# A change to a kernel

A Trainium2 kernel in raw Bass. Each change is traced through the code before it is run; then its result is given, and at the end why.

## The inputs

From the reference program:

~~~python
D_MODEL = 1024
BATCH = 1
SEQ = 512
DEPTH = 1
DEC_BATCH = 8
DEC_SEQ = 4
PAST_LEN = 4096
PAGE_SIZE = 128
H_A = 4
DV_A = D_MODEL // H_A
DK_A = DV_A // 2
CHUNK = 64
F_BIAS_LO = 3.0
F_BIAS_HI = 6.0
V_DIM = 128
H_B = D_MODEL // V_DIM
NOPE_DIM = 128
ROPE_DIM = 64
Q_LORA = 256
KV_LORA = 128
ROPE_THETA = 10000.0
Q_BLOCK = 128
SM_SCALE = (NOPE_DIM + ROPE_DIM) ** -0.5
D_FF = 2816
EPS = 1e-6
POOL_NUM = 5
POOL_DEN = 4
IN_SPLITS = (H_A * DK_A, H_A * DK_A, H_A * DV_A, H_A, H_A, H_A * DV_A, Q_LORA, KV_LORA, ROPE_DIM, D_MODEL, D_MODEL)
IN_COLS = 2 * H_A * DK_A + 2 * H_A * DV_A + 2 * H_A + Q_LORA + KV_LORA + ROPE_DIM + 2 * D_MODEL
kernel_name = "mlstm_mla_macaron_sandwich_step"
~~~

The reference program's inputs, by name, type and shape:

~~~text
x_prompt: float32 [1, 512, 1024]
x_sample: float32 [8, 4, 1024]
cache_kv_latent: float32 [1, 320, 128, 128]
cache_k_rope: float32 [1, 320, 128, 64]
state_mlstm_C: float32 [1, 8, 4, 256, 128]
state_mlstm_n: float32 [1, 8, 4, 128]
state_mlstm_m: float32 [1, 8, 4]
page_table: int32 [8, 32]
norm_ffn1_pre: float32 [1, 1024]
norm_ffn1_post: float32 [1, 1024]
w_ffn1_gu: float32 [1, 1024, 5632]
w_ffn1_down: float32 [1, 2816, 1024]
norm_mix_pre: float32 [1, 1024]
norm_mix_post: float32 [1, 1024]
w_in: float32 [1, 1024, 5576]
b_gates: float32 [1, 8]
w_uq: float32 [1, 256, 1536]
norm_q_lat: float32 [1, 256]
norm_kv_lat: float32 [1, 128]
w_uk: float32 [1, 128, 8, 128]
w_uv: float32 [1, 128, 8, 128]
norm_mlstm_h: float32 [1, 1024]
w_out: float32 [1, 1024, 1024]
norm_ffn2_pre: float32 [1, 1024]
norm_ffn2_post: float32 [1, 1024]
w_ffn2_gu: float32 [1, 1024, 5632]
w_ffn2_down: float32 [1, 2816, 1024]
~~~

## The kernel

This version passes the check below. Parts that the changes do not touch are left out, as marked.

~~~python
from contextlib import ExitStack
import concourse.bass as bass
from concourse import mybir
F32 = mybir.dt.float32
F32R = mybir.dt.float32r
I32 = mybir.dt.int32
ACT = mybir.ActivationFunctionType
ALU = mybir.AluOpType
AX = mybir.AxisListType
P = 128
D = 1024
KD = D // P
SEQ = 512
NB, TS = 8, 4
NS = NB * TS
T = SEQ + NS
HT = T // 2
FF = 2816
KF = FF // P
HA, DK, DV = 4, 128, 256
HB = 8
ROPE = 64
PAST, PAGE = 4096, 128
NPG = PAST // PAGE
NG = NB // 4
NCH = NPG // 4
EPS = 1e-6
SM = float(128 + ROPE) ** -0.5
DKS = float(DK) ** -0.5
NEG = -1e30
NT = SEQ // P
HT_T = HB * TS
SBUF_START, SBUF_END = 16512, 229344
UNIT = 11 * P
STAGE = {}
# ... lines 36 to 41 left out
ORDER = list(STAGE)
UNITS = _u
V_F1PRE, V_F1POST, V_MPRE, V_MPOST, V_F2PRE, V_F2POST, V_HN = (8 * i for i in range(7))
V_CQ, V_CKV, V_BI, V_BF = 56, 58, 59, 60
NV = 61
K_ID, K_PERM, K_MT, K_MQ, K_COS, K_SIN, K_BM, K_SMQ, K_SEL, K_SMT, K_OH = (
    0, 128, 256, 384, 512, 512 + T, 512 + 2 * T, 768 + 2 * T, 832 + 2 * T, 1344 + 2 * T, 1376 + 2 * T)
NK = K_OH + NB
class Ring:
    def __init__(self, banks):
        self.banks, self.n, self.at = banks, 0, {}
    def plan(self, names, trips=1):
        names = list(names)
        assert trips == 1 or len(names) % 2 == 0
        for k, name in enumerate(names):
            assert name not in self.at
            self.at[name] = (self.n + k, len(names))
        self.n += len(names) * trips
    def index(self, name, trip):
        first, per = self.at[name]
        return first + per * trip if isinstance(trip, int) else trip * per + first
    def bank(self, name):
        return self.banks[self.at[name][0] % 2]
    def earlier(self, name, trip=0):
        k = self.index(name, trip)
        return None if isinstance(k, int) and k < 2 else k - 1
    def filled(self, name, trip=0):
        return self.index(name, trip) + 1
    def taken(self, name, trip=0):
        return self.index(name, trip) + 1
def layer(nc, xT, w_gu1, w_dn1, w_in, w_out, w_gu2, w_dn2, w_pair, w_uv, vecs_d, consts_d, c0, m0_d, pages_d,
          lat_t, rope_t, lat, yT, ckv_out, kr_out, pC_out, pm_out, sC_out, sm_out):
    x_mid = nc.dram_tensor("x_mid", (P, KD, T), F32, kind="Internal").ap()
    weights = {"gu1": w_gu1, "dn1": w_dn1, "in": w_in, "out": w_out, "gu2": w_gu2, "dn2": w_dn2}
    with ExitStack() as ctx:
        def sem(name):
            return ctx.enter_context(nc.semaphore(name))
        cursor = [SBUF_START]
        def size(shape):
            n = 4
            for s in shape[1:]:
                n *= s
            return (n + 31) // 32 * 32
        def at(name, shape, where, dt=F32):
            assert where + size(shape) <= SBUF_END, (name, where + size(shape) - SBUF_END)
            return nc.alloc_sbuf_tensor_at(name, shape, dt, offset=where)
        def put(name, shape, dt=F32):
            t = at(name, shape, cursor[0], dt)
            cursor[0] += size(shape)
            return t
# ... lines 92 to 94 left out
        GT_AT = cursor[0]
        gt = put("gt", [P, 2, T])
        SG_AT = cursor[0]
# ... lines 98 to 108 left out
        X_AT = cursor[0]
        xhi = put("x_hi", [P, KD, T], F32R)
        XL_AT = cursor[0]
        xlo = put("x_lo", [P, KD, T], F32R)
        y_ffn = at("y_ffn", [P, KD, T], XL_AT)
        Z_AT = cursor[0]
# ... lines 115 to 117 left out
        cursor[0] = Z_AT
        qk = put("qk", [P, 2 * HA, T])
        V_AT = cursor[0]
# ... lines 121 to 125 left out
        krT = put("krT", [P, T])
        L_AT = cursor[0]
# ... lines 128 to 135 left out
        PT_AT = cursor[0]
# ... lines 137 to 150 left out
        cursor[0] = X_AT
        vtok = put("vtok", [P, NT + 1, HA, 257])
        ckvtok = put("ckvtok", [P, NT + 1, P])
        consts = put("consts", [P, NK])
        assert cursor[0] <= Z_AT, cursor[0] - Z_AT
        olat = at("olat", [P, HB, T], Z_AT)
        y_mix = at("y_mix", [P, KD, T], V_AT)
        kt = at("kt", [P, 4, SEQ], V_AT)
        vt = at("vt", [P, 4, SEQ], V_AT + 4 * 4 * SEQ)
        pr = at("pr", [P, NT, SEQ], V_AT)
        prT = at("prT", [P, 2, SEQ], V_AT + 4 * 4 * SEQ)
        cursor[0] = L_AT
        s_all = [put("s0", [P, PAST + NS]), at("s1", [P, PAST + NS], X_AT)]
        ktr = put("ktr", [ROPE, 4, SEQ])
        PAIR_END = cursor[0]
        qlat_s = put("qlat_s", [P, NB, HT_T])
        qrope_s = put("qrope_s", [ROPE, NB, HT_T])
        ptab = put("ptab", [1, NB * NPG], I32)
        sst = put("sst", [P, 32])
        pnn = put("pnn", [P, NS])
        ptnn = put("ptnn", [NS, P])
        wuv = put("wuv", [P, HB * P])
        cursor[0] = L_AT
# ... lines 174 to 177 left out
        qr = put("qr", [P, T])
# ... lines 179 to 183 left out
        acc = [ctx.enter_context(nc.psum_tensor(f"acc{i}", [P, 2, 512], F32)) for i in range(2)]
        A = Ring([ctx.enter_context(nc.psum_tensor(f"bank_a{i}", [P, 512], F32)) for i in range(2)])
        V = Ring([ctx.enter_context(nc.psum_tensor(f"bank_v{i}", [P, 512], F32)) for i in range(2)])
# ... lines 187 to 226 left out
        st_landed, st_out = [sem(f"st_landed{i}") for i in range(2)], [sem(f"st_out{i}") for i in range(2)]
        small_out = sem("small_out")
        mlstm_out = sem("mlstm_out")
        pair_landed, qr_ready, qs_done = sem("pair_landed"), sem("qr_ready"), sem("qs_done")
        mx_ready, ex_ready, inv_ready, pr_ready = sem("mx_ready"), sem("ex_ready"), sem("inv_ready"), sem("pr_ready")
        ptab_landed, wuv_landed = sem("ptab_landed"), sem("wuv_landed")
        kt_landed, vt_landed = [sem(f"kt_landed{j}") for j in range(4)], [sem(f"vt_landed{j}") for j in range(4)]
        kt_used, vt_used = sem("kt_used"), sem("vt_used")
        smx_ready, sex_ready, pn_ready, pnn_ready, so_read = (
            sem("smx_ready"), sem("sex_ready"), sem("pn_ready"), sem("pnn_ready"), sem("so_read"))
        mg_ready = sem("mg_ready")
        ident, perm = consts[:, K_ID:K_ID + P], consts[:, K_PERM:K_PERM + P]
        mask_st, mask_qk = consts[:, K_MT:K_MT + P], consts[:, K_MQ:K_MQ + P]
# ... lines 240 to 244 left out
        NORM = dict(f1pre=0, f1post=1, mpre=2, mpost=3, f2pre=4, f2post=5)
        def f32(ap):
            return ap.bitcast(F32)
        def halves(ap):
            return ap.rearrange("p (a t) -> p a t", a=2)
        def one(ap, i):
            return ap[bass.ds(i, 1)].rearrange("a p n -> (a p) n")
        def trips(eng, n, body):
            body(0)
            with eng.Fori(1, n - 1) as i:
                body(i)
            body(n - 1)
        def col(t, i, n=1):
            if isinstance(i, int):
                return t[:, i, :]
            return t[:, bass.ds(i, 1), :].rearrange("p a t -> p (a t)")
        block = ctx.enter_context(nc.Block())
        @block.sync
        def _(sp):
            sp.dma_start(x[:], xT).then_inc(in_landed, 16)
            sp.dma_start(vecs[:], vecs_d).then_inc(in_landed, 16)
            def weight_units(name, u, n):
                first, _, tiles, _, _ = STAGE[name]
                for j in range(n):
                    if not isinstance(u, int) or first + u + j >= 2:
                        sp.wait_ge(w_split, u + (first + j - 1))
                    src = weights[name][u + j] if isinstance(u, int) else one(weights[name], u + j)
                    sp.dma_start(raw[:, j % 2, 0:tiles * P], src).then_inc(w_landed[j % 2], 16)
            def weight_stage(name, start=0):
                n = STAGE[name][1]
                if start:
                    weight_units(name, start, 4 - start)
                elif name == "gu1":
                    weight_units(name, 0, 4)
                lo = 1 if start or name == "gu1" else 0
                with sp.Fori(lo, n // 4) as i:
                    weight_units(name, 4 * i, 4)
# ... lines 282 to 295 left out
            sp.wait_ge(lat_ready, 1)
            sp.dma_start(ckv_out, ckvT[:]).then_inc(small_out, 16)
            sp.dma_start(kr_out, krT[0:ROPE, :]).then_inc(small_out, 16)
            sp.wait_ge(row_sums, 1)
            sp.dma_start(pm_out, sml[0:4, 49:50]).then_inc(small_out, 16)
            sp.dma_start(sm_out, sml[0:4, 56:64]).then_inc(small_out, 16)
            for h in range(HA):
                sp.wait_ge(v_read, V.taken(f"u{h}{NB - 1}"))
                sp.dma_start(sC_out[h], st[:, h % 2, :]).then_inc(st_out[h % 2], 16)
                if h + 2 < HA:
                    sp.wait_ge(st_out[h % 2], 16 * (h // 2 + 1))
                    sp.dma_start(st[:, h % 2, :], c0[h + 2]).then_inc(st_landed[h % 2], 16)
            sp.dma_start(pC_out, pC[:]).then_inc(small_out, 16)
            sp.wait_ge(small_out, 16 * 5)
            for s in range(2):
                sp.wait_ge(st_out[s], 32)
            sp.wait_ge(mlstm_out, 1)
            sp.dma_start(ptab[:], pages_d).then_inc(ptab_landed, 16)
            sp.dma_start(wuv[:], w_uv).then_inc(wuv_landed, 16)
            sp.dma_start(wp[:], w_pair[0]).then_inc(pair_landed, 16)
            with sp.Fori(1, HB // 2) as hp:
                sp.wait_ge(a_ready, A.filled("ql11", hp + -1))
                sp.dma_start(wp[:], one(w_pair, hp)).then_inc(pair_landed, 16)
            sp.wait_ge(ptab_landed, 16)
            sp.wait_ge(v_read, V.taken("o1", HB // 2 - 1))
            sp.wait_ge(qs_done, HB)
            def keys(g, c):
                for j in range(4):
                    if not (g == 0 and isinstance(c, int)):
                        if j < 3:
                            sp.wait_ge(kt_used, c * 3 + (3 * NCH * g + j - 2))
                        else:
                            sp.wait_ge(a_ready, c + A.index(f"S{g}0", 0))
                    for q in range(4):
                        p = sp.value_load(ptab[0:1, bass.ds(c * 4 + ((4 * g + j) * NPG + q), 1)] if not isinstance(c, int)
                                          else ptab[0:1, (4 * g + j) * NPG + q:(4 * g + j) * NPG + q + 1],
                                          min_val=0, max_val=lat.shape[0] - 1)
                        sp.dma_start(kt[:, j, q * PAGE:(q + 1) * PAGE], one(lat_t, p)).then_inc(kt_landed[j], 16)
                        sp.dma_start(ktr[:, j, q * PAGE:(q + 1) * PAGE], one(rope_t, p)).then_inc(kt_landed[j], 16)
            def values(g, c):
                for j in range(4):
                    if not (g == 0 and isinstance(c, int)):
                        sp.wait_ge(vt_used, c * 4 + (4 * NCH * g + j - 3))
                    for q in range(4):
                        p = sp.value_load(ptab[0:1, bass.ds(c * 4 + ((4 * g + j) * NPG + q), 1)] if not isinstance(c, int)
                                          else ptab[0:1, (4 * g + j) * NPG + q:(4 * g + j) * NPG + q + 1],
                                          min_val=0, max_val=lat.shape[0] - 1)
                        sp.dma_start(vt[:, j, q * PAGE:(q + 1) * PAGE], one(lat, p)).then_inc(vt_landed[j], 16)
            for load in (keys, values):
                load(0, 0)
                with sp.Fori(1, NCH) as c:
                    load(0, c)
                with sp.Fori(0, NCH) as c:
                    load(1, c)
            weight_stage("out", 2)
            sp.wait_ge(x_split, 3 * KD)
            sp.dma_start(x[:], x_mid).then_inc(x_back, 16)
            weight_stage("gu2")
            weight_stage("dn2")
            sp.wait_ge(x_new, 3 * KD)
            sp.dma_start(yT, x[:]).then_inc(x_out, 16)
            sp.wait_ge(x_out, 16)
        @block.tensor
        def _(pe):
            def bank_a(name, trip=0):
                if A.earlier(name, trip) is not None:
                    pe.wait_ge(a_read, A.earlier(name, trip))
                return A.bank(name)
            def bank_v(name, trip=0):
                if V.earlier(name, trip) is not None:
                    pe.wait_ge(v_read, V.earlier(name, trip))
                return V.bank(name)
            def unit(U, slot, G, pair, hi, lo, tiles, first, last, ready=None, ready_at=0):
                pe.wait_ge(w_split, U + 1)
                if first and (not isinstance(G, int) or G >= 2):
# ... lines 371 to 381 left out
            def sum_squares(norm):
                pe.wait_ge(sq_added, KD * (NORM[norm] + 1))
                for a in range(2):
                    b = bank_a(f"{norm}{a}")
                    nc.tensor.matmul(b[:, 0:HT], ones[:], accq[:, a * HT:(a + 1) * HT],
                                     start=True, stop=True).then_inc(a_ready, 1)
            def dense(name, norm, x_at):
                u0, n, _, g0, _ = STAGE[name]
                def body(i):
                    for j in range(4):
                        start = isinstance(i, int) and i == 0 and j == 0
                        unit(4 * i + (u0 + j), j % 2, 4 * i + (g0 + j), j % 2, xhi, xlo, range(KD), True, True,
                             x_split if start else None, x_at)
                        if start and norm:
                            sum_squares(norm)
# ... lines 397 to 401 left out
            def down(name, h_at):
                u0, n, _, g0, _ = STAGE[name]
                def body(i):
                    for j in range(4):
                        start = isinstance(i, int) and i == 0 and j < 2
                        unit(4 * i + (u0 + j), j % 2, 2 * i + (g0 + j // 2), j // 2, hhi, hlo,
                             range(11 * (j % 2), 11 * (j % 2) + 11), j % 2 == 0, j % 2 == 1,
                             h_ready if start else None, h_at + 11 * (j % 2))
                trips(pe, n // 4, body)
            def blocks(b, srcs):
                at_col = 0
                for src in srcs:
                    r, c = src.shape
                    ins = nc.tensor.transpose(b[0:c, at_col:at_col + r], src, ident[0:r, 0:r])
                    at_col += r
                return ins
            def tiles_of(t):
                return [t[:, i * P:(i + 1) * P] for i in range(NT)]
# ... lines 420 to 425 left out
            for a in range(2):
                nc.tensor.matmul(bank_a(f"lat{a}")[:, 0:HT], ones[:], sq[:, 0, a * HT:(a + 1) * HT],
                                 start=True, stop=True).then_inc(a_ready, 1)
            pe.wait_ge(lat_sq, 3)
            for a in range(2):
                b = bank_a(f"latq{a}")
                nc.tensor.matmul(b[:, 0:HT], ones[:], sq[:, 1, a * HT:(a + 1) * HT], start=True, stop=False)
                nc.tensor.matmul(b[:, 0:HT], ones[:], sg[:, 0, a * HT:(a + 1) * HT],
                                 start=False, stop=True).then_inc(a_ready, 1)
            pe.wait_ge(c_landed, 32)
            for a in range(2):
                nc.tensor.matmul(bank_v(f"kr{a}")[0:ROPE, 0:HT], perm[0:ROPE, 0:ROPE],
                                 kraw[0:ROPE, a * HT:(a + 1) * HT], start=True, stop=True).then_inc(v_ready, 1)
            for v in range(2 * HA):
                blocks(bank_a(f"v{v}"), tiles_of(vT[:, v, :])).then_inc(a_ready, 1)
# ... lines 441 to 452 left out
            for h in range(HA):
                nc.tensor.matmul(bank_a(f"bm{h}")[:, 0:SEQ], sel[:, h, :], rows2[:, 0:SEQ],
                                 start=True, stop=True).then_inc(a_ready, 1)
                b = bank_a(f"bs{h}")
                nc.tensor.matmul(b[:, 0:NS], sel[:, h, :], rows2[:, SEQ:T], start=True, stop=True)
                nc.tensor.matmul(b[:, NS:72], sel[:, h, :], sml[0:4, 0:40], start=True, stop=True).then_inc(a_ready, 1)
                blocks(bank_a(f"kt{h}"), tiles_of(qk[:, HA + h, :])).then_inc(a_ready, 1)
                nc.tensor.transpose(bank_a(f"kts{h}")[0:NS, 0:P], qk[:, HA + h, SEQ:T], ident).then_inc(a_ready, 1)
                for j in range(NT):
                    nc.tensor.matmul(bank_v(f"s{h}{j}")[:, 0:SEQ - j * P], qk[:, HA + h, j * P:(j + 1) * P],
                                     qk[:, h, j * P:SEQ], start=True, stop=True).then_inc(v_ready, 1)
                nc.tensor.matmul(bank_v(f"ss{h}")[0:NS, 0:NS], qk[:, HA + h, SEQ:T], qk[:, h, SEQ:T],
                                 start=True, stop=True).then_inc(v_ready, 1)
                for i in range(NT):
                    pe.wait_ge(v_read, V.taken(f"s{h}{i}"))
# ... lines 468 to 480 left out
                ins.then_inc(v_ready, 1)
                pe.wait_ge(a_read, A.taken(f"kt{h}"))
                b = bank_v(f"pc{h}")
                for i in range(NT):
# ... lines 485 to 487 left out
                for r in range(NB):
                    nc.tensor.matmul(bank_v(f"u{h}{r}")[:, 0:257], akb[:, r, :], vtok[0:NS, NT, h, :],
                                     start=True, stop=True).then_inc(v_ready, 1)
                pe.wait_ge(hs_ready, h + 1)
                for a in range(2):
# ... lines 493 to 496 left out
            with pe.Fori(0, HB // 2) as hp:
# ... lines 498 to 505 left out
                for a in range(2):
                    pe.wait_ge(a_read, A.taken(f"q2{a}", hp))
                    nc.tensor.matmul(bank_v(f"rot{a}", hp)[:, 0:HT], perm, qrx[:, a * HT:(a + 1) * HT],
                                     start=True, stop=True).then_inc(v_ready, 1)
                for e in range(2):
                    for a in range(2):
                        b = bank_a(f"ql{e}{a}", hp)
                        nc.tensor.matmul(b[:, 0:HT], wp[:, 768 + e * P:768 + (e + 1) * P], qn[:, e, a * HT:(a + 1) * HT],
                                         start=True, stop=True).then_inc(a_ready, 1)
                pe.wait_ge(a_read, A.taken("ql11", hp))
                pe.wait_ge(qr_ready, hp * 2 + 2)
                for e in range(2):
                    for i in range(NT):
# ... lines 519 to 521 left out
                        nc.tensor.matmul(b[:, 0:(i + 1) * P], qr[ROPE * e:ROPE * (e + 1), i * P:(i + 1) * P],
                                         krT[ROPE * e:ROPE * (e + 1), 0:(i + 1) * P],
                                         start=False, stop=True).then_inc(a_ready, 1)
                    o = bank_v(f"o{e}", hp)
                    for i in range(NT):
# ... lines 527 to 533 left out
                    ins.then_inc(v_ready, 1)
            pe.wait_ge(qs_done, HB)
            for g in range(NG):
                with pe.Fori(0, NCH // 2) as i:
                    for s in range(2):
                        b = bank_a(f"S{g}{s}", i)
                        for j in range(4):
                            pe.wait_ge(kt_landed[j], i * 256 + 128 * (NCH * g + s + 1))
                            r = b[j * HT_T:(j + 1) * HT_T, :]
                            nc.tensor.matmul(r, qlat_s[:, 4 * g + j, :], kt[:, j, :], start=True, stop=False)
                            ins = nc.tensor.matmul(r, qrope_s[:, 4 * g + j, :], ktr[:, j, :], start=False, stop=True)
                            if j < 3:
                                ins.then_inc(kt_used, 1)
                        ins.then_inc(a_ready, 1)
                b = bank_a(f"new{g}")
                for j in range(4):
                    r = b[j * HT_T:(j + 1) * HT_T, 0:NS]
                    nc.tensor.matmul(r, qlat_s[:, 4 * g + j, :], ckvT[:, SEQ:T], start=True, stop=False)
                    ins = nc.tensor.matmul(r, qrope_s[:, 4 * g + j, :], krT[0:ROPE, SEQ:T], start=False, stop=True)
                ins.then_inc(a_ready, 1)
            for g in range(NG):
                o = [acc[j // 2][:, j % 2, 0:HT_T] for j in range(4)]
                pe.wait_ge(pnn_ready, g + 1)
                nc.tensor.transpose(bank_a(f"nt{g}")[0:NS, 0:P], pnn[:], ident).then_inc(a_ready, 1)
                pe.wait_ge(a_read, A.taken(f"nt{g}"))
# ... lines 559 to 565 left out
                def chunk_pair(i, last):
                    for s in range(2):
                        pe.wait_ge(pn_ready, i * 2 + (NCH * g + s + 1))
                        blocks(bank_a(f"p{g}{s}", i), tiles_of(pn[:, s, :])).then_inc(a_ready, 1)
                    for s in range(2):
                        pe.wait_ge(a_read, A.taken(f"p{g}{s}", i))
                        for j in range(4):
                            pe.wait_ge(vt_landed[j], i * 128 + 64 * (NCH * g + s + 1))
                            for q in range(4):
                                ins = nc.tensor.matmul(o[j], vt[:, j, q * P:(q + 1) * P],
                                                       ptn[:, s, q * P + j * HT_T:q * P + (j + 1) * HT_T],
                                                       start=False, stop=last and s == 1 and q == 3)
                            ins.then_inc(vt_used, 1)
                with pe.Fori(0, NCH // 2 - 1) as i:
                    chunk_pair(i, False)
                chunk_pair(NCH // 2 - 1, True)
            pe.wait_ge(wuv_landed, 16)
            pe.wait_ge(so_read, 4 * NG)
            for h in range(HB):
                for a in range(2):
                    nc.tensor.matmul(bank_v(f"y{h}{a}")[:, 0:HT], wuv[:, h * P:(h + 1) * P],
                                     olat[:, h, a * HT:(a + 1) * HT], start=True, stop=True).then_inc(v_ready, 1)
            dense("out", None, 2 * KD)
            sum_squares("mpost")
# ... lines 590 to 593 left out
        def _(act):
            own = [0]
            def link(ins):
                own[0] += 1
                ins.then_inc(achain, 1)
                act.wait_ge(achain, own[0])
            def hi_part(U, slot, tiles):
                act.wait_ge(w_landed[slot], (U // 2 if isinstance(U, int) else U[0]) * 16 + 16)
                if not isinstance(U, int) or U >= 2:
                    act.wait_ge(w_used, (U if isinstance(U, int) else U[1]) - 1)
                nc.scalar.activation(whi[:, slot, 0:tiles * P], raw[:, slot, 0:tiles * P], ACT.Copy)\
                    .then_inc(w_hi, 1)
            def next_unit(name, i, j, n):
                first, units, tiles, _, _ = STAGE[name]
                if isinstance(i, int) and 4 * i + j + 1 == units:
                    if name == ORDER[-1]:
                        return
                    tiles = STAGE[ORDER[ORDER.index(name) + 1]][2]
                U = first + j + 1
                if isinstance(i, int):
                    hi_part(4 * i + U, U % 2, tiles)
                else:
                    hi_part((i * 2 + U // 2, i * 4 + U), U % 2, tiles)
            def norm_in(norm, gain):
                n0 = KD * NORM[norm]
                for k in range(KD):
                    if norm != "f1pre":
                        act.wait_ge(x_new, KD * (1 if norm == "mpre" else 2) + k + 1 - KD)
                    nc.scalar.activation(xhi[:, k, :], x[:, k, :], ACT.Copy, scale=vecs[:, gain + k:gain + k + 1])\
                        .then_inc(xhi_done, 1)
                    if n0 + k >= 2:
                        act.wait_ge(sq_added, n0 + k - 1)
                    nc.scalar.activation(sq[:, k % 2, :], x[:, k, :], ACT.Square).then_inc(sq_written, 1)
            def rms(norm, out):
                for a in range(2):
                    act.wait_ge(a_ready, A.filled(f"{norm}{a}"))
                    nc.scalar.activation(out[:, a * HT:(a + 1) * HT], A.bank(f"{norm}{a}")[:, 0:HT], ACT.Sqrt,
                                         scale=1.0 / D, bias=eps[:]).then_inc(a_read, 1)
            def gate_up(name, norm, h_at):
                u0, n, _, g0, _ = STAGE[name]
                def body(i):
                    for j in range(4):
                        next_unit(name, i, j, n)
                        if isinstance(i, int) and i == 0 and j == 0:
                            rms(norm, rpre)
                        pair = i * 2 + (h_at + j // 2)
                        if j % 2 == 0:
                            act.wait_ge(acc_read, i * 4 + (g0 + j + 1))
                            nc.scalar.activation(sg[:, 0, :], gt[:, 0, :], ACT.Silu).then_inc(g_act, 1)
                        else:
                            act.wait_ge(h_full, pair + 1)
                            nc.scalar.activation(col(hhi, i * 2 + j // 2), sg[:, 1, :], ACT.Copy)\
                                .then_inc(h_hi_done, 1)
                trips(act, n // 4, body)
            def take_y(y, i, m, U, n):
                act.wait_ge(w_used, U + 1)
                src = acc[m % 2][:, :, 0:HT]
                nc.scalar.activation(halves(col(y, i)), src, ACT.Copy)
                act.wait_ge(sq_added, n - 1)
                nc.scalar.activation(halves(sq[:, m % 2, :]), src, ACT.Square).then_inc(acc_read, 1)
            def down(name, norm):
                u0, n, _, g0, _ = STAGE[name]
                def body(i):
                    for j in range(4):
                        next_unit(name, i, j, n)
                        if j % 2:
                            take_y(y_ffn, i * 2 + j // 2, j // 2, i * 4 + (u0 + j), i * 2 + (KD * NORM[norm] + j // 2))
                trips(act, n // 4, body)
                rms(norm, rt)
# ... lines 663 to 708 left out
            act.wait_ge(kr_half, 2)
            nc.scalar.activation(krT[ROPE:P, :], krT[0:ROPE, :], ACT.Copy).then_inc(kr_ready, 1)
            act.wait_ge(a_ready, A.filled("ct"))
            nc.scalar.activation(ckvtok[:, 0:NT, :], A.bank("ct")[:].rearrange("p (i n) -> p i n", i=NT), ACT.Copy)\
# ... lines 713 to 727 left out
            for h in range(HA):
# ... lines 729 to 733 left out
                nc.scalar.activation(smp[:], A.bank(f"bs{h}")[:, 0:72], ACT.Copy).then_inc(a_read, 1)
                act.wait_ge(a_ready, A.filled(f"kt{h}"))
                if h:
                    act.wait_ge(v_read, V.taken(f"pc{h - 1}"))
# ... lines 738 to 746 left out
                for j in range(NT + 1):
                    if h or j >= 2:
                        act.wait_ge(v_read, V.taken(f"s{h}{j - 2}") if j >= 2 else
                                    V.taken(f"s{h - 1}3" if j == 1 else f"ss{h - 1}"))
                    act.wait_ge(nmd_ready, 2 * h + (1 if j < NT else 2))
# ... lines 752 to 781 left out
                def take(e, i):
                    act.wait_ge(a_ready, A.filled(f"sc{e}{i}", hp))
                    nc.scalar.activation(pr[:, i, 0:(i + 1) * P], A.bank(f"sc{e}{i}")[:, 0:(i + 1) * P], ACT.Copy)\
                        .then_inc(a_read, 1)
                def expo(e, i):
                    act.wait_ge(mx_ready, hp * 8 + (4 * e + i + 1))
                    nc.scalar.activation(pr[:, i, 0:(i + 1) * P], pr[:, i, 0:(i + 1) * P], ACT.Exp, scale=SM,
                                         bias=sst[:, 4 + i:5 + i], accum_out=sst[:, 8 + i:9 + i]).then_inc(ex_ready, 1)
                def turned(e, i):
                    act.wait_ge(a_ready, A.filled(f"tr{e}{i}", hp))
                    nc.scalar.activation(prT[:, i % 2, 0:(i + 1) * P], A.bank(f"tr{e}{i}")[:, 0:(i + 1) * P], ACT.Copy)\
                        .then_inc(a_read, 1)
# ... lines 794 to 838 left out
        def _(dve):
            own = [0]
            def link(ins):
                own[0] += 1
                ins.then_inc(vchain, 1)
                dve.wait_ge(vchain, own[0])
            def loop_link(trip, per, k, ins):
                ins.then_inc(vchain, 1)
                dve.wait_ge(vchain, trip * per + (own[0] + k))
            def lo_part(U, slot, tiles):
                dve.wait_ge(w_hi, U + 1)
                nc.vector.tensor_tensor(wlo[:, slot, 0:tiles * P], raw[:, slot, 0:tiles * P],
                                        f32(whi[:, slot, 0:tiles * P]), ALU.subtract).then_inc(w_split, 1)
            def next_unit(name, i, j):
                first, units, tiles, _, _ = STAGE[name]
                if isinstance(i, int) and 4 * i + j + 1 == units:
                    if name == ORDER[-1]:
                        return
                    tiles = STAGE[ORDER[ORDER.index(name) + 1]][2]
                lo_part(i * 4 + (first + j + 1), (first + j + 1) % 2, tiles)
# ... lines 859 to 881 left out
            SQ = dict(f1pre=0, mpre=KD, f2pre=2 * KD)
            def inverse(out, src, name):
                dve.wait_ge(a_read, A.taken(f"{name}1"))
                link(nc.vector.reciprocal(out[:], src[:]))
            def gate_up(name, norm, h_at):
                u0, n, _, g0, _ = STAGE[name]
                def body(i):
                    for j in range(4):
                        next_unit(name, i, j)
                        if isinstance(i, int) and i == 0 and j == 0:
                            inverse(rpre, rpre, norm)
                        pair = i * 2 + (h_at + j // 2)
                        tile = i * 2 + j // 2
                        dve.wait_ge(w_used, i * 4 + (u0 + j + 1))
                        src, r = acc[j % 2][:, :, 0:HT], halves(rpre[:])
                        nc.vector.tensor_tensor(halves(gt[:, j % 2, :]), src, r, ALU.mult).then_inc(acc_read, 1)
                        if j % 2:
                            dve.wait_ge(g_act, pair + 1)
                            dve.wait_ge(acc_read, i * 4 + (g0 + j + 1))
                            if not isinstance(pair, int) or pair:
                                dve.wait_ge(h_ready, pair)
                            nc.vector.tensor_tensor(sg[:, 1, :], gt[:, 1, :], sg[:, 0, :], ALU.mult).then_inc(h_full, 1)
                            dve.wait_ge(h_hi_done, pair + 1)
                            nc.vector.tensor_tensor(col(hlo, tile), sg[:, 1, :], f32(col(hhi, tile)), ALU.subtract)\
                                .then_inc(h_ready, 1)
                trips(dve, n // 4, body)
            def sum_square(G, n, slot, first):
                dve.wait_ge(acc_read, G + 1)
                if first:
                    ins = nc.vector.tensor_copy(accq[:], sq[:, slot, :])
                else:
                    dve.wait_ge(sq_added, n)
                    ins = nc.vector.tensor_tensor(accq[:], accq[:], sq[:, slot, :], ALU.add)
                ins.then_inc(sq_added, 1)
            def down(name, norm):
                u0, n, _, g0, _ = STAGE[name]
                def body(i):
                    for j in range(4):
                        next_unit(name, i, j)
                        if j % 2:
                            sum_square(i * 2 + (g0 + j // 2), i * 2 + (KD * NORM[norm] + j // 2), j // 2,
                                       isinstance(i, int) and i == 0 and j == 1)
                trips(dve, n // 4, body)
                inverse(rpost, rt, norm)
# ... lines 926 to 936 left out
            def group(i, j, out):
                dve.wait_ge(w_used, i * 4 + (u0 + j + 1))
                nc.vector.tensor_tensor(halves(out), acc[j % 2][:, :, 0:HT], r, ALU.mult).then_inc(acc_read, 1)
# ... lines 940 to 972 left out
            Z, LOG, LF, B, M, MT = range(6)
# ... lines 974 to 985 left out
            for a in range(2):
# ... lines 987 to 991 left out
                dve.wait_ge(v_read, V.taken(f"kr{a}"))
                nc.vector.tensor_tensor(krT[0:ROPE, h_], krT[0:ROPE, h_], tmp[0:ROPE, h_], ALU.add).then_inc(kr_half, 1)
            dve.wait_ge(row_log, 1)
            dve.wait_ge(rows_clear, 1)
            link(nc.vector.scalar_tensor_tensor(out=lf, in0=z, scalar=0.0, in1=rowt[:, LOG, :], op0=ALU.min,
                                                op1=ALU.subtract))
            def by_req(ap):
                return ap.rearrange("p (b t) -> p b t", b=NB)
# ... lines 1000 to 1090 left out
                                                         op0=ALU.mult, op1=ALU.mult)
                ins.then_inc(v_read, 1)
            dve.wait_ge(v_read, V.taken(f"hs{HA - 1}"))
            dve.wait_ge(small_out, 16 * 5)
            for s in range(2):
                dve.wait_ge(st_out[s], 32)
            nc.vector.memset(sst[:], 0.0).then_inc(mlstm_out, 1)
            with dve.Fori(0, HB // 2) as hp:
                for a in range(2):
                    h_ = slice(a * HT, (a + 1) * HT)
                    dve.wait_ge(v_ready, V.filled(f"rot{a}", hp))
                    nc.vector.tensor_tensor(tmp[:, h_], V.bank(f"rot{a}")[:, 0:HT], sin[:, h_], ALU.mult)\
                        .then_inc(v_read, 1)
                    loop_link(hp, 18, a + 1, nc.vector.tensor_tensor(qr[:, h_], qrx[:, h_], cos[:, h_], ALU.mult))
                    dve.wait_ge(v_read, V.taken(f"rot{a}", hp))
                    nc.vector.tensor_tensor(qr[:, h_], qr[:, h_], tmp[:, h_], ALU.add).then_inc(qr_ready, 1)
                dve.wait_ge(a_read, A.taken("ql11", hp))
                dve.wait_ge(qr_ready, hp * 2 + 2)
                for e in range(2):
                    nc.vector.tensor_copy(qlat_s[:, :, bass.ds(hp * (2 * TS) + e * TS, TS)],
                                          ql[:, e, SEQ:T].rearrange("p (b t) -> p b t", b=NB))
                    nc.vector.tensor_copy(qrope_s[:, :, bass.ds(hp * (2 * TS) + e * TS, TS)],
                                          qr[ROPE * e:ROPE * (e + 1), SEQ:T].rearrange("p (b t) -> p b t", b=NB))\
                        .then_inc(qs_done, 1)
                def highest(e, i):
                    dve.wait_ge(a_read, A.taken(f"sc{e}{i}", hp))
                    d = pr[:, i, i * P:(i + 1) * P]
                    k = 3 + 8 * e
                    loop_link(hp, 18, k + 2 * i, nc.vector.tensor_tensor(d, d, mask_qk, ALU.add))
                    loop_link(hp, 18, k + 2 * i + 1, nc.vector.reduce_max(sst[:, i:i + 1], pr[:, i, 0:(i + 1) * P], AX.X))
                    nc.vector.tensor_scalar(sst[:, 4 + i:5 + i], sst[:, i:i + 1], -SM, None, ALU.mult).then_inc(mx_ready, 1)
# ... lines 1122 to 1142 left out
            for g in range(NG):
# ... lines 1144 to 1149 left out
                with dve.Fori(0, NCH // 2) as i:
                    for s in range(2):
                        dve.wait_ge(a_ready, A.index(f"p{g}{s}", i) - 1)
                        nc.vector.tensor_scalar(pn[:, s, :], s_all[g][:, bass.ds(i * (2 * SEQ) + s * SEQ, SEQ)], inv,
                                                None, ALU.mult).then_inc(pn_ready, 1)
                dve.wait_ge(vt_used, 4 * NCH * (g + 1))
                for j in range(4):
                    b = SEQ + TS * (4 * g + j)
# ... lines 1158 to 1206 left out
def constants():
    import numpy as np
    k = np.zeros((P, NK), np.float32)
    k[:, K_ID:K_ID + P] = np.eye(P)
    for i in range(P):
        k[i, K_PERM + (i // ROPE) * ROPE + (i + ROPE // 2) % ROPE] = 1
    s, t = np.arange(P)[:, None], np.arange(P)[None, :]
    k[:, K_MT:K_MT + P] = np.where(s <= t, 0, NEG)
    k[:, K_MQ:K_MQ + P] = np.where(t <= s, 0, NEG)
    half = ROPE // 2
    freq = (np.float32(10000.0) ** (-np.arange(half, dtype=np.float32) / np.float32(half))).astype(np.float32)
    pos = np.concatenate([np.arange(SEQ), PAST + np.tile(np.arange(TS), NB)]).astype(np.float32)
    ang = (freq[:, None] * pos[None, :]).astype(np.float32)
    k[:, K_COS:K_COS + T] = np.tile(np.cos(ang), (4, 1))
    k[:, K_SIN:K_SIN + T] = np.tile(np.concatenate([-np.sin(ang), np.sin(ang)]), (2, 1))
    own = np.repeat(np.eye(NB, dtype=np.float32), TS, axis=1)
    k[:, K_BM:K_BM + NB * NS] = own.reshape(-1)
    req, tok = np.arange(NS) // TS, np.arange(NS) % TS
    for g in range(NG):
        r, q = 4 * g + np.arange(P)[:, None] // HT_T, np.arange(P)[:, None] % TS
        k[:, K_SMQ + g * NS:K_SMQ + (g + 1) * NS] = np.where((req[None] == r) & (tok[None] <= q), 0, NEG)
    for h in range(HA):
        k[h, K_SEL + h * P:K_SEL + (h + 1) * P] = 1
    k[0:NS, K_SMT:K_SMT + NS] = np.where((req[:, None] == req[None]) & (tok[:, None] <= tok[None]), 0, NEG)
    k[0:NS, K_OH:K_OH + NB] = own.T
    return k
def kernel(**inputs):
# ... lines 1234 to 1237 left out
    def columns(w, n):
        return w.reshape(KD, P, n, P).transpose(2, 1, 0, 3).reshape(n, P, KD * P)
    def gate_up(w):
        w = w.reshape(D, 2, KF, P).transpose(0, 2, 1, 3).reshape(D, 2 * FF)
        return columns(w, 2 * KF)
    def down(w):
        return w.reshape(2, 11, P, KD, P).transpose(3, 0, 2, 1, 4).reshape(2 * KD, P, 11 * P)
    def rows_of(v, n):
        return v.reshape(n, P).T
# ... lines 1247 to 1259 left out
    for at, name, n in ((V_F1PRE, "norm_ffn1_pre", 8), (V_F1POST, "norm_ffn1_post", 8), (V_MPRE, "norm_mix_pre", 8),
                        (V_MPOST, "norm_mix_post", 8), (V_F2PRE, "norm_ffn2_pre", 8),
                        (V_F2POST, "norm_ffn2_post", 8), (V_HN, "norm_mlstm_h", 8), (V_CQ, "norm_q_lat", 2),
                        (V_CKV, "norm_kv_lat", 1)):
        vecs[:, at:at + n] = rows_of(a[name][0], n)
    vecs[0:HA, V_BI], vecs[0:HA, V_BF] = a["b_gates"][0, 0:HA], a["b_gates"][0, HA:]
    xs = np.concatenate([a["x_prompt"][0], a["x_sample"].reshape(NS, D)])
    c0 = np.concatenate([a["state_mlstm_C"][0].transpose(1, 3, 0, 2),
                         a["state_mlstm_n"][0].transpose(1, 2, 0)[..., None]], axis=3)
    feeds = [
        ("xT", xs.T.reshape(KD, P, T).transpose(1, 0, 2)),
        ("w_gu1", gate_up(a["w_ffn1_gu"][0])), ("w_dn1", down(a["w_ffn1_down"][0])), ("w_in", w_in),
        ("w_out", columns(a["w_out"][0], KD)),
        ("w_gu2", gate_up(a["w_ffn2_gu"][0])), ("w_dn2", down(a["w_ffn2_down"][0])),
        ("w_pair", w_pair), ("w_uv", a["w_uv"][0].reshape(P, HB * P)),
        ("vecs", vecs), ("consts", constants()),
        ("c0", c0.reshape(HA, P, NB * 257)), ("m0", a["state_mlstm_m"][0].T),
        ("pages", a["page_table"].reshape(1, -1).astype(np.int32)),
        ("lat_t", a["cache_kv_latent"][0].transpose(0, 2, 1)),
        ("rope_t", a["cache_k_rope"][0].transpose(0, 2, 1)), ("lat", a["cache_kv_latent"][0]),
    ]
    outs = [("yT", (P, KD, T)), ("ckv", (P, T)), ("kr", (ROPE, T)), ("pC", (P, HA, 257)), ("pm", (HA, 1)),
            ("sC", (HA, P, NB * 257)), ("sm", (HA, NB))]
    nc = bacc.Bacc("TRN2", target_bir_lowering=False, num_devices=1)
    arrays, args = {}, []
    for name, v in feeds:
        v = np.ascontiguousarray(v)
        arrays[f"in_{name}"] = v
        args.append(nc.dram_tensor(f"in_{name}", v.shape, mybir.dt.from_np(v.dtype), kind="ExternalInput").ap())
    for name, shape in outs:
        args.append(nc.dram_tensor(f"out_{name}", shape, F32, kind="ExternalOutput").ap())
# ... lines 1291 to 1301 left out
~~~

## The check

Each version is built for the chip and then run in the instruction-level simulator with its race detector on. The run must end, and the outputs must be finite and agree with the reference within bounds. A version can fail by a data race, a semaphore race, a deadlock, NaN or inf, wrong values, a read of memory that it has not written, or a refusal by the build. The simulator fills memory that was never written with NaN and refuses most reads of bytes that still belong to an earlier tile.

## Change 1, to the kernel above

~~~diff
--- before.py
+++ after.py
@@ -70,7 +70,7 @@
     def taken(self, name, trip=0):
         return self.index(name, trip) + 1
 def layer(nc, xT, w_gu1, w_dn1, w_in, w_out, w_gu2, w_dn2, w_pair, w_uv, vecs_d, consts_d, c0, m0_d, pages_d,
-          lat_t, rope_t, lat, yT, ckv_out, kr_out, pC_out, pm_out, sC_out, sm_out):
+          key_t, lat, yT, ckv_out, kr_out, pC_out, pm_out, sC_out, sm_out):
     x_mid = nc.dram_tensor("x_mid", (P, KD, T), F32, kind="Internal").ap()
     weights = {"gu1": w_gu1, "dn1": w_dn1, "in": w_in, "out": w_out, "gu2": w_gu2, "dn2": w_dn2}
     with ExitStack() as ctx:
@@ -155,16 +155,16 @@
         assert cursor[0] <= Z_AT, cursor[0] - Z_AT
         olat = at("olat", [P, HB, T], Z_AT)
         y_mix = at("y_mix", [P, KD, T], V_AT)
-        kt = at("kt", [P, 4, SEQ], V_AT)
-        vt = at("vt", [P, 4, SEQ], V_AT + 4 * 4 * SEQ)
+        vt = at("vt", [P, 8, SEQ], V_AT)
         pr = at("pr", [P, NT, SEQ], V_AT)
         prT = at("prT", [P, 2, SEQ], V_AT + 4 * 4 * SEQ)
         cursor[0] = L_AT
         s_all = [put("s0", [P, PAST + NS]), at("s1", [P, PAST + NS], X_AT)]
-        ktr = put("ktr", [ROPE, 4, SEQ])
+        cursor[0] = max(cursor[0], L_AT + size([P, 1024]) + 2 * size([P, 2, T]) + 2 * size([P, T]))
         PAIR_END = cursor[0]
+        kt = put("kt", [P, 4, 4, PAGE + ROPE])
         qlat_s = put("qlat_s", [P, NB, HT_T])
-        qrope_s = put("qrope_s", [ROPE, NB, HT_T])
+        qrope_s = put("qrope_s", [P, 2, NB, HT_T])
         ptab = put("ptab", [1, NB * NPG], I32)
         sst = put("sst", [P, 32])
         pnn = put("pnn", [P, NS])
@@ -230,7 +230,7 @@
         pair_landed, qr_ready, qs_done = sem("pair_landed"), sem("qr_ready"), sem("qs_done")
         mx_ready, ex_ready, inv_ready, pr_ready = sem("mx_ready"), sem("ex_ready"), sem("inv_ready"), sem("pr_ready")
         ptab_landed, wuv_landed = sem("ptab_landed"), sem("wuv_landed")
-        kt_landed, vt_landed = [sem(f"kt_landed{j}") for j in range(4)], [sem(f"vt_landed{j}") for j in range(4)]
+        kt_landed, vt_landed = [sem(f"kt_landed{j}") for j in range(4)], [sem(f"vt_landed{j}") for j in range(8)]
         kt_used, vt_used = sem("kt_used"), sem("vt_used")
         smx_ready, sex_ready, pn_ready, pnn_ready, so_read = (
             sem("smx_ready"), sem("sex_ready"), sem("pn_ready"), sem("pnn_ready"), sem("so_read"))
@@ -319,6 +319,10 @@
             sp.wait_ge(ptab_landed, 16)
             sp.wait_ge(v_read, V.taken("o1", HB // 2 - 1))
             sp.wait_ge(qs_done, HB)
+            def page(g, j, n):
+                first = (4 * g + j) * NPG
+                entry = ptab[0:1, first + n:first + n + 1] if isinstance(n, int) else ptab[0:1, bass.ds(n + first, 1)]
+                return sp.value_load(entry, min_val=0, max_val=lat.shape[0] - 1)
             def keys(g, c):
                 for j in range(4):
                     if not (g == 0 and isinstance(c, int)):
@@ -327,25 +331,20 @@
                         else:
                             sp.wait_ge(a_ready, c + A.index(f"S{g}0", 0))
                     for q in range(4):
-                        p = sp.value_load(ptab[0:1, bass.ds(c * 4 + ((4 * g + j) * NPG + q), 1)] if not isinstance(c, int)
-                                          else ptab[0:1, (4 * g + j) * NPG + q:(4 * g + j) * NPG + q + 1],
-                                          min_val=0, max_val=lat.shape[0] - 1)
-                        sp.dma_start(kt[:, j, q * PAGE:(q + 1) * PAGE], one(lat_t, p)).then_inc(kt_landed[j], 16)
-                        sp.dma_start(ktr[:, j, q * PAGE:(q + 1) * PAGE], one(rope_t, p)).then_inc(kt_landed[j], 16)
-            def values(g, c):
-                for j in range(4):
-                    if not (g == 0 and isinstance(c, int)):
-                        sp.wait_ge(vt_used, c * 4 + (4 * NCH * g + j - 3))
-                    for q in range(4):
-                        p = sp.value_load(ptab[0:1, bass.ds(c * 4 + ((4 * g + j) * NPG + q), 1)] if not isinstance(c, int)
-                                          else ptab[0:1, (4 * g + j) * NPG + q:(4 * g + j) * NPG + q + 1],
-                                          min_val=0, max_val=lat.shape[0] - 1)
-                        sp.dma_start(vt[:, j, q * PAGE:(q + 1) * PAGE], one(lat, p)).then_inc(vt_landed[j], 16)
-            for load in (keys, values):
+                        sp.dma_start(kt[:, j, q, :], one(key_t, page(g, j, c * 4 + q))).then_inc(kt_landed[j], 16)
+            def values(g, i):
+                for s in range(2):
+                    for j in range(4):
+                        if not (g == 0 and isinstance(i, int)):
+                            sp.wait_ge(vt_used, i * 8 + (4 * NCH * g + 4 * s + j - 7))
+                        for q in range(4):
+                            sp.dma_start(vt[:, 4 * s + j, q * PAGE:(q + 1) * PAGE],
+                                         one(lat, page(g, j, i * 8 + (4 * s + q)))).then_inc(vt_landed[4 * s + j], 16)
+            for load, n in ((keys, NCH), (values, NCH // 2)):
                 load(0, 0)
-                with sp.Fori(1, NCH) as c:
+                with sp.Fori(1, n) as c:
                     load(0, c)
-                with sp.Fori(0, NCH) as c:
+                with sp.Fori(0, n) as c:
                     load(1, c)
             weight_stage("out", 2)
             sp.wait_ge(x_split, 3 * KD)
@@ -538,10 +537,12 @@
                     for s in range(2):
                         b = bank_a(f"S{g}{s}", i)
                         for j in range(4):
-                            pe.wait_ge(kt_landed[j], i * 256 + 128 * (NCH * g + s + 1))
-                            r = b[j * HT_T:(j + 1) * HT_T, :]
-                            nc.tensor.matmul(r, qlat_s[:, 4 * g + j, :], kt[:, j, :], start=True, stop=False)
-                            ins = nc.tensor.matmul(r, qrope_s[:, 4 * g + j, :], ktr[:, j, :], start=False, stop=True)
+                            pe.wait_ge(kt_landed[j], i * 128 + 64 * (NCH * g + s + 1))
+                            r = b[j * HT_T:(j + 1) * HT_T, :].rearrange("p (q t) -> p q t", q=4)
+                            nc.tensor.matmul(r, qlat_s[:, 4 * g + j, :], kt[:, j, :, 0:PAGE], start=True, stop=False)
+                            for u in range(2):
+                                ins = nc.tensor.matmul(r[:, :, u * ROPE:(u + 1) * ROPE], qrope_s[:, u, 4 * g + j, :],
+                                                       kt[:, j, :, PAGE:], start=False, stop=u == 1)
                             if j < 3:
                                 ins.then_inc(kt_used, 1)
                         ins.then_inc(a_ready, 1)
@@ -549,7 +550,7 @@
                 for j in range(4):
                     r = b[j * HT_T:(j + 1) * HT_T, 0:NS]
                     nc.tensor.matmul(r, qlat_s[:, 4 * g + j, :], ckvT[:, SEQ:T], start=True, stop=False)
-                    ins = nc.tensor.matmul(r, qrope_s[:, 4 * g + j, :], krT[0:ROPE, SEQ:T], start=False, stop=True)
+                    ins = nc.tensor.matmul(r, qrope_s[:, 0, 4 * g + j, :], krT[:, SEQ:T], start=False, stop=True)
                 ins.then_inc(a_ready, 1)
             for g in range(NG):
                 o = [acc[j // 2][:, j % 2, 0:HT_T] for j in range(4)]
@@ -570,9 +571,9 @@
                     for s in range(2):
                         pe.wait_ge(a_read, A.taken(f"p{g}{s}", i))
                         for j in range(4):
-                            pe.wait_ge(vt_landed[j], i * 128 + 64 * (NCH * g + s + 1))
+                            pe.wait_ge(vt_landed[4 * s + j], i * 64 + 64 * (NCH // 2 * g + 1))
                             for q in range(4):
-                                ins = nc.tensor.matmul(o[j], vt[:, j, q * P:(q + 1) * P],
+                                ins = nc.tensor.matmul(o[j], vt[:, 4 * s + j, q * P:(q + 1) * P],
                                                        ptn[:, s, q * P + j * HT_T:q * P + (j + 1) * HT_T],
                                                        start=False, stop=last and s == 1 and q == 3)
                             ins.then_inc(vt_used, 1)
@@ -1094,6 +1095,8 @@
             dve.wait_ge(small_out, 16 * 5)
             for s in range(2):
                 dve.wait_ge(st_out[s], 32)
+            for u in range(2):
+                nc.vector.memset(qrope_s[(1 - u) * ROPE:(2 - u) * ROPE, u, :, :], 0.0)
             nc.vector.memset(sst[:], 0.0).then_inc(mlstm_out, 1)
             with dve.Fori(0, HB // 2) as hp:
                 for a in range(2):
@@ -1109,9 +1112,10 @@
                 for e in range(2):
                     nc.vector.tensor_copy(qlat_s[:, :, bass.ds(hp * (2 * TS) + e * TS, TS)],
                                           ql[:, e, SEQ:T].rearrange("p (b t) -> p b t", b=NB))
-                    nc.vector.tensor_copy(qrope_s[:, :, bass.ds(hp * (2 * TS) + e * TS, TS)],
-                                          qr[ROPE * e:ROPE * (e + 1), SEQ:T].rearrange("p (b t) -> p b t", b=NB))\
-                        .then_inc(qs_done, 1)
+                    for u in range(2):
+                        ins = nc.vector.tensor_copy(qrope_s[u * ROPE:(u + 1) * ROPE, u, :, bass.ds(hp * (2 * TS) + e * TS, TS)],
+                                                    qr[ROPE * e:ROPE * (e + 1), SEQ:T].rearrange("p (b t) -> p b t", b=NB))
+                    ins.then_inc(qs_done, 1)
                 def highest(e, i):
                     dve.wait_ge(a_read, A.taken(f"sc{e}{i}", hp))
                     d = pr[:, i, i * P:(i + 1) * P]
@@ -1266,6 +1270,8 @@
     xs = np.concatenate([a["x_prompt"][0], a["x_sample"].reshape(NS, D)])
     c0 = np.concatenate([a["state_mlstm_C"][0].transpose(1, 3, 0, 2),
                          a["state_mlstm_n"][0].transpose(1, 2, 0)[..., None]], axis=3)
+    rope_t = a["cache_k_rope"][0].reshape(-1, 2, ROPE, ROPE).transpose(0, 1, 3, 2).reshape(-1, P, ROPE)
+    key_t = np.concatenate([a["cache_kv_latent"][0].transpose(0, 2, 1), rope_t], axis=2)
     feeds = [
         ("xT", xs.T.reshape(KD, P, T).transpose(1, 0, 2)),
         ("w_gu1", gate_up(a["w_ffn1_gu"][0])), ("w_dn1", down(a["w_ffn1_down"][0])), ("w_in", w_in),
@@ -1275,8 +1281,7 @@
         ("vecs", vecs), ("consts", constants()),
         ("c0", c0.reshape(HA, P, NB * 257)), ("m0", a["state_mlstm_m"][0].T),
         ("pages", a["page_table"].reshape(1, -1).astype(np.int32)),
-        ("lat_t", a["cache_kv_latent"][0].transpose(0, 2, 1)),
-        ("rope_t", a["cache_k_rope"][0].transpose(0, 2, 1)), ("lat", a["cache_kv_latent"][0]),
+        ("key_t", key_t), ("lat", a["cache_kv_latent"][0]),
     ]
     outs = [("yT", (P, KD, T)), ("ckv", (P, T)), ("kr", (ROPE, T)), ("pC", (P, HA, 257)), ("pm", (HA, 1)),
             ("sC", (HA, P, NB * 257)), ("sm", (HA, NB))]
~~~

### Trace

1. The hunks, in order.
- Signature: `lat_t, rope_t` become one input `key_t`.
- Layout: `vt` becomes [P, 8, SEQ] at V_AT. `ktr` goes. The cursor takes a `max`. `kt` becomes [P, 4, 4, 192] after PAIR_END. `qrope_s` becomes [P, 2, NB, HT_T].
- Semaphores: `vt_landed` grows from 4 to 8.
- SP: a helper `page`; one key DMA per page; `values` loads two chunks per trip under new `vt_used` waits.
- PE scores: new `kt_landed` count, 3-D PSUM output `r`, two rope matmuls per j.
- PE `new{g}`: `qrope_s[:, 0, ...]` against `krT[:, SEQ:T]`.
- PE values: `vt_landed[4*s+j]`, `vt[:, 4*s+j, ...]`.
- DVE: two memsets of `qrope_s`; two copies per head.
- Host: `key_t` is built and fed.

2. Bytes per partition. T = 544, NCH = 8, NG = 2, HT_T = 32.
- `s0` is 4128·4 = 16512.
- The new bound is 4096 + 2·4352 + 2·2176 = 17152, so PAIR_END = L_AT + 17152. Before it was L_AT + 16512 + 8192 = L_AT + 24704.
- `kt` takes 12288 bytes, up to L_AT + 29440. `qlat_s` (1024) follows, then `qrope_s` (2048) at L_AT + 30464.
- The end of the chain rises by 29440 − 24704 + 1024 = 5760 bytes. L_AT comes from left-out lines, so the total against SBUF_END cannot be formed.
- `vt` covers V_AT to V_AT + 16384, exactly the old `kt` plus the old `vt`.

3. Does `kt` land on live pair buffers? The second `cursor[0] = L_AT` chain (`wp`, `qr` and others) is mostly left out. Printed uses give `wp` columns up to 768 + 256 = 1024, `qn` and `ql` as two-slice tensors, and `qrx` and `qr` as [P, T]. That matches the 17152 bound. In any case SP loads keys only after `sp.wait_ge(v_read, V.taken("o1", HB // 2 - 1))` and `sp.wait_ge(qs_done, HB)`.

4. Key DMA counts. Each chunk now gives 4 DMAs × 16 = 64 per `kt_landed[j]`. PE waits for `i*128 + 64*(8g+s+1)`, with chunk c = 2i+s.
- g=0: c=0 gives 64, c=1 gives 128, c=7 gives 384+128 = 512.
- g=1: c=0 gives 576, c=7 gives 384+640 = 1024 = 16·64.

Can a later chunk fill an earlier count? Slot j<3 waits for `kt_used` ≥ 3c+24g+j−2; at g=0, c=1, j=0 that is 1, the increment after chunk 0, j=0. The increment sits on the u=1 matmul. The Trainium skill, "TensorE: Matmul & The Clock Gate", states that matmuls start and end in program order, so all three readers of the slot are done. Slot 3 waits on `a_ready`, carried by the same last matmul. Only one chunk per slot is in flight, and each wait value is a full total.

5. Value counts. `vt_used` rises once per (chunk, j), numbered 4C+j+1 for C = 8g+2i+s. Slot 4s+j was last read at chunk C−2, so it needs 4(C−2)+j+1 = 32g+8i+4s+j−7. That is the printed wait.
- g=0, i=1, s=0, j=0 gives 1.
- g=1, i=0, s=1, j=3 gives 32.
- g=1, i=3, s=1, j=3 gives 56.

`vt_landed` gains 64 per pair trip. PE waits for `i*64 + 64*(4g+1)`: 64 first, 256 at g=0, i=3, 320 at g=1, i=0, 512 last. SP loads 8 trips, and 8·64 = 512. Page index `i*8 + 4s + q` reaches 31 = NPG−1, so `ptab` stays below 256 entries. Each SP wait depends on a pair already loaded, so no cycle forms.

6. A removed wait? The first value load has no wait, as before, but it now covers V_AT to V_AT + 8192, which was `kt` and is still `pr`. `kt` has moved away. `pr` and `prT` are last used inside the pair loop, which the `v_read` wait on `o1` of step 3 closes earlier on the same SP queue. Who reads `prT` before `o1` is in left-out lines. Later users of V_AT (`y_mix`) come after `dense("out", ...)` on PE, behind all `vt` readers.

7. Arithmetic of the rope term. `rope_t[page, 64u+r, t]` holds `k_rope[page, 64u+t, r]`. `qrope_s[:, u]` holds q on partitions 64u..64u+63 and zero elsewhere. Contracting over 128 partitions gives the score of token 64u+t, written to column q·128+64u+t, the same column the latent matmul fills. `key_t` is [pages, 128, 192], matching `kt[:, j, q, :]`.

8. PSUM bits. The latent matmul has `start=True` and writes all 512 columns of quadrant j, setting every bit. Both strided matmuls then add on disjoint columns, 4×64 elements against a moving operand of 4×64. Later dims step inside the 512-column row, dim 0 alone picks partitions, and the output is fp32 in one bank. The printed lines do not show how the builder treats a strided 3-D output, or the u=0 matmul that ends without `stop`.

9. `new{g}` now reads `krT[64:128]`. ACT writes it with `activation(krT[ROPE:P, :], krT[0:ROPE, :], ACT.Copy)` over all T columns. The values are finite and meet zeros of `qrope_s[64:128, 0]`. PE has already read `krT[ROPE*e:...]` with e=1 in the pair loop, so this later read follows whatever ordered that one; the `kr_ready` wait itself is left out.

10. DVE writes of `qrope_s`. The memsets write [64:128, u=0] and [0:64, u=1]. The copies write [0:64, u=0] and [64:128, u=1]. The four regions are disjoint and cover the tensor once hp·8+e·4 has run 0..28. `qs_done` still rises 8 times.

Is the memset ordered before PE's read? The memsets carry no increment. The next `memset(sst...)` increments `mlstm_out`, which SP waits on. DVE then passes `loop_link` and `dve.wait_ge(qr_ready, hp*2+2)`, waiting on its own later instructions before the copies, and PE waits `qs_done` ≥ 8. The Trainium skill, "PSUM — Partial Sum Buffer", gives the VectorE queue as strict FIFO. In that order the `qs_done` increment, which sits on a later VectorE copy, covers the memsets. The u=0 copy has the same shape of dependence: `qs_done` rides on the u=1 copy behind it, as it already covered the `qlat_s` copy.

11. Do the memsets overwrite live mLSTM data? `qrope_s` moved from L_AT + 25728 to L_AT + 30464. The memsets follow the waits on `v_read` (`hs3`), `small_out` ≥ 80 and both `st_out` ≥ 32, which are the waits that precede `memset(sst...)` and release the region through `mlstm_out`. The copies have one SBUF input each, at partition 0 or 64, so the two-quadrant VectorE hang condition does not arise.

12. Weighing. All semaphore counts close on first, middle and last trips, and the arithmetic matches. Open points are the 5760-byte growth against an unseen L_AT and the builder's handling of the strided PSUM output. The riskiest new access is PE's read of the zeroed halves of `qrope_s`, closed by `pe.wait_ge(qs_done, HB)`. No printed line shows a certain fault, so the forecast is a pass, with a build refusal as the likeliest alternative.

Verdict before the run: it passes the check (chance of passing: 66 in 100).

### Result

The version passed the check.

## Why change 1 passed

A near version failed with a data race:

~~~text
PsumBankConflict: PSUM bank conflict (core 0): PE WRITE(bank_a0) and the earlier PE WRITE(bank_a0) both use PSUM bank 4, partitions 0-31, and nothing orders them: the earlier instruction is PE instruction #5858 and engine PE is only synchronized with PE instructions through #5856. PSUM collision: two Tensor Engine matmuls from different row tiles (stationary operands at SBUF partitions 0 and 64, tiling mode 64x32) write the same PSUM bank quadrant (partitions 0-31 and 0-31) without ordering. The PE array runs different row tiles of one tiling mode concurrently; on trn2 this is NRT error 1004 (PSUM_COLLISION) at 4 or more fp32 columns per matmul and silently wrong sums at 1-2 columns.
[cut]
~~~

From that version to this one (the hunks that bear on the fault; 2 others are left out):

~~~diff
--- before.py
+++ after.py
@@ -165,5 +165,5 @@
         kt = put("kt", [P, 4, 4, PAGE + ROPE])
         qlat_s = put("qlat_s", [P, NB, HT_T])
-        qrope_s = put("qrope_s", [P, NB, HT_T])
+        qrope_s = put("qrope_s", [P, 2, NB, HT_T])
         ptab = put("ptab", [1, NB * NPG], I32)
         sst = put("sst", [P, 32])
@@ -542,7 +542,6 @@
                             nc.tensor.matmul(r, qlat_s[:, 4 * g + j, :], kt[:, j, :, 0:PAGE], start=True, stop=False)
                             for u in range(2):
-                                at_p = slice(u * ROPE, (u + 1) * ROPE)
-                                ins = nc.tensor.matmul(r[:, :, u * ROPE:(u + 1) * ROPE], qrope_s[at_p, 4 * g + j, :],
-                                                       kt[at_p, j, :, PAGE:], start=False, stop=True)
+                                ins = nc.tensor.matmul(r[:, :, u * ROPE:(u + 1) * ROPE], qrope_s[:, u, 4 * g + j, :],
+                                                       kt[:, j, :, PAGE:], start=False, stop=u == 1)
                             if j < 3:
                                 ins.then_inc(kt_used, 1)
@@ -1097,4 +1096,6 @@
             for s in range(2):
                 dve.wait_ge(st_out[s], 32)
+            for u in range(2):
+                nc.vector.memset(qrope_s[(1 - u) * ROPE:(2 - u) * ROPE, u, :, :], 0.0)
             nc.vector.memset(sst[:], 0.0).then_inc(mlstm_out, 1)
             with dve.Fori(0, HB // 2) as hp:
~~~

The most fragile place is the pair of rope matmuls in the score loop. Both write PSUM rows `b[j * HT_T:(j + 1) * HT_T, :]`, one bank and one 32-partition quadrant, back to back with no wait between them.

The near version sliced both operands with `at_p = slice(u * ROPE, (u + 1) * ROPE)`. Its stationary operands `qrope_s[at_p, 4 * g + j, :]` were 64×32 tiles starting at partitions 0 and 64. The message names that shape: tiling mode 64x32, two PE writes to `bank_a0`, partitions 0-31. The pair is likely u=0 and u=1 at j=0.

The rule stands in the message and in the Trainium skill, "PSUM — Partial Sum Buffer": matmuls from different row tiles of one tiling mode must not write one bank quadrant unsynchronised. Program order does not separate them.

This version uses `qrope_s[:, u, 4 * g + j, :]` against `kt[:, j, :, PAGE:]`. Both span all 128 partitions from partition 0, so there is one row tile. The line `nc.vector.memset(qrope_s[(1 - u) * ROPE:(2 - u) * ROPE, u, :, :], 0.0)` zeroes the other 64 rows, so each matmul still picks its own half of the page. The result is a simulator result; the chip was not run.

The trace in hindsight. The pass was reached without the deciding check: no step asked whether the two rope matmuls into one bank quadrant come from different row tiles. Step 7 noted the contraction "over 128 partitions" only for the arithmetic, and step 8 checked the bits, the columns and the form of the output, not the row tiles. Step 12 ranked the zeroed halves of `qrope_s` as riskiest.

The result settles the 5760-byte growth, the strided 3-D PSUM output and the u=0 matmul without `stop`. It also shows no race reported on the memsets of step 10. Steps 2, 3, 6 and 9 rested on left-out lines (L_AT, the pair buffers, the readers of `prT`, the `kr_ready` wait).

To carry over. When a change splits one matmul into several that write the same PSUM bank and quadrant, read the start partition, height and tiling mode of each stationary operand: 64-row operands at partitions 0 and 64 are different row tiles and, in one tiling mode, collide without a wait or an explicit drain. Operands over all 128 partitions avoid this, and then the padding rows need a writer ordered before the first matmul.
